# A change to a kernel

A Trainium2 kernel in raw Bass. Each change is traced through the code before it is run; then its result is given, and at the end why.

## The inputs

From the reference program:

~~~python
D_MODEL = 1024
BATCH = 1
SEQ = 512
DEPTH = 2
DEC_BATCH = 8
DEC_SEQ = 8
PAST_LEN = 4096
PAGE_SIZE = 128
N_MIXERS = 2
N_HGRN_LAYERS = (DEPTH + 1) // 2
N_S5_LAYERS = DEPTH // 2
HGRN_HEAD_DIM = 128
HGRN_HEADS = D_MODEL // HGRN_HEAD_DIM
HGRN_CHUNK = 32
S5_GROUP_CH = 16
S5_GROUPS = D_MODEL // S5_GROUP_CH
S5_STATE = 64
S5_DT_MIN = 1e-3
S5_DT_MAX = 1e-1
D_FF = 2816
MACARON_SCALE = 0.5
EPS = 1e-6
GATE_FLOOR = 1e-30
kernel_name = "hgrn2_s5_macaron_hybrid_step"
_drawn_inputs = setup_inputs
def setup_inputs(seed: int = 0) -> dict:
    key = jax.random.key(seed)
    ks = iter(jax.random.split(key, 32))
    f32 = jnp.float32
    def nrm(shape, scale):
        return jax.random.normal(next(ks), shape, f32) * scale
    def gain(shape):
        return 1.0 + nrm(shape, 0.02)
    D, F = D_MODEL, D_FF
    G, GC, P = S5_GROUPS, S5_GROUP_CH, S5_STATE
    H, K = HGRN_HEADS, HGRN_HEAD_DIM
    NA, NB = N_HGRN_LAYERS, N_S5_LAYERS
    return {
        "x_prompt": nrm((BATCH, SEQ, D), 1.0),
        "x_sample": nrm((DEC_BATCH, DEC_SEQ, D), 1.0),
        "state_hgrn": nrm((NA, DEC_BATCH, H, K, K), 0.3),
        "state_s5_re": nrm((NB, DEC_BATCH, G, P), 0.1),
        "state_s5_im": nrm((NB, DEC_BATCH, G, P), 0.1),
        "ln_ffn1": gain((DEPTH, D)),
        "ffn1_w_in": nrm((DEPTH, D, 2 * F), D ** -0.5),
        "ffn1_w_out": nrm((DEPTH, F, D), F ** -0.5),
        "ln_mix": gain((DEPTH, D)),
        "ln_ffn2": gain((DEPTH, D)),
        "ffn2_w_in": nrm((DEPTH, D, 2 * F), D ** -0.5),
        "ffn2_w_out": nrm((DEPTH, F, D), F ** -0.5),
        "hgrn_lb_logits": nrm((DEPTH, D), 0.1),
        "hgrn_w_in": nrm((NA, D, 4 * D), D ** -0.5),
        "hgrn_gnorm": gain((NA, K)),
        "hgrn_w_out": nrm((NA, D, D), D ** -0.5),
        "s5_a_re": -0.5 + nrm((NB, G, P), 0.01),
        "s5_a_im": jnp.pi * jnp.arange(P, dtype=f32) + nrm((NB, G, P), 0.01),
        "s5_log_dt": jax.random.uniform(next(ks), (NB, G), f32, math.log(S5_DT_MIN), math.log(S5_DT_MAX)),
        "s5_b_re": nrm((NB, G, P, GC), (2 * GC) ** -0.5),
        "s5_b_im": nrm((NB, G, P, GC), (2 * GC) ** -0.5),
        "s5_c_re": nrm((NB, G, GC, P), (2 * P) ** -0.5),
        "s5_c_im": nrm((NB, G, GC, P), (2 * P) ** -0.5),
        "s5_d": nrm((NB, D), 1.0),
        "s5_w_glu": nrm((NB, D, 2 * D), D ** -0.5),
        "ln_final": gain((D,)),
    }
def setup_inputs(seed=0):
    import zlib
    import numpy as np
    out = dict(_drawn_inputs(seed))
    spreads = {}
    factors = {'ln_ffn1': 3.681,
     'ln_ffn2': 5.747,
     'hgrn_gnorm': 15.982,
     's5_a_re': 16.727,
     's5_c_re': 24.504,
     's5_c_im': 24.648,
     'ln_final': 7.822}
    for name, (base, spread) in spreads.items():
        noise = np.random.default_rng([zlib.crc32(name.encode()), seed]).standard_normal(out[name].shape)
        drawn = base * np.exp(spread * noise) if base else spread * noise
        out[name] = __import__('jax').numpy.asarray(drawn.astype(out[name].dtype))
    for name, factor in factors.items():
        out[name] = (out[name] * factor).astype(out[name].dtype)
    return out
~~~

## The kernel

This version passes the check below. Parts that the changes do not touch are left out, as marked.

~~~python
from contextlib import ExitStack
import concourse.bass as bass
from concourse import mybir
F32 = mybir.dt.float32
F32R = mybir.dt.float32r
I32 = mybir.dt.int32
U8 = mybir.dt.uint8
ALU = mybir.AluOpType
ACT = mybir.ActivationFunctionType
D_MODEL = 1024
SEQ = 512
DEC_BATCH = 8
DEC_SEQ = 8
D_FF = 2816
HEADS = 8
GROUPS = 64
GROUP_CH = 16
# ... lines 18 to 20 left out
P = 128
SAMPLE = DEC_BATCH * DEC_SEQ
T = SEQ + SAMPLE
HALF = T // 2
T_PAD = SEQ + P
BANK = 512
NK = D_MODEL // P
CHUNKS = SEQ // P
# ... lines 29 to 32 left out
LIFT = 8
BLOCKS = T // LIFT
PROMPT_BLOCKS = SEQ // LIFT
ST = GROUPS // 2
ST_CT = ST // NK
G_CT = GROUPS // NK
UNIT = NK * 2 * P
# ... lines 40 to 42 left out
        self.kind, self.name, self.pairs, self.kt, self.cols = kind, name, pairs, kt, cols
        self.size = kt * cols * P
        self.pair0, self.tile0 = at["pair"], at["tile"]
# ... lines 46 to 51 left out
    at = {"pair": 0, "tile": 0}
# ... lines 53 to 67 left out
        self.eng, self.sem, self.base, self.n = eng, sem, 0, 0
# ... lines 69 to 77 left out
        done, self.base, self.n = self.n, self.base + self.n, 0
        return done
def build_trunk(nc, x_prompt, x_sample, state_hgrn, state_s5_re, state_s5_im, ln_ffn1, ffn1_w_in, ffn1_w_out,
# ... lines 81 to 83 left out
    PH, END = phases()
    place = {"at": nc.sbuf_base + (-nc.sbuf_base) % 64}
    limit = nc.sbuf_usable_end
    def sb(name, shape, dt=F32, at=None):
        size = 1 if dt == U8 else 4
        for n in shape[1:]:
            size *= n
        size += -size % 32
        where = place["at"] if at is None else at
        if at is None:
            place["at"] += size
        assert where + size <= limit, (name, where + size, limit)
        return nc.alloc_sbuf_tensor_at(name, shape, dt, offset=where)
    x = sb("x", [P, NK, T])
    h_at = place["at"]
    h_hi = sb("h_hi", [P, NK, T], F32R)
    h_lo = sb("h_lo", [P, NK, T], F32R)
    w_raw = [sb(f"w_raw{j}", [P, UNIT]) for j in range(2)]
    w_hi = [sb(f"w_hi{j}", [P, UNIT], F32R) for j in range(2)]
    w_lo = [sb(f"w_lo{j}", [P, UNIT], F32R) for j in range(2)]
# ... lines 104 to 106 left out
    ident = sb("ident", [P, P])
    ones = sb("ones", [P, P])
    eps_t = sb("eps_t", [P, 1])
    table = sb("table", [P, 1])
    rows_rs = sb("rows_rs", [P, CHUNKS + 1])
# ... lines 112 to 127 left out
    t_a = sb("t_a", [P, T])
# ... lines 129 to 132 left out
    lam_c = sb("lam_c", [P, 3, ST])
    lam_sc = sb("lam_sc", [P, 24, ST])
# ... lines 135 to 138 left out
    b_blk = sb("b_blk", [P, 2, ST_CT, 2 * GROUP_CH])
    c_in = sb("c_in", [P, 2, 2, STATE])
    c_t = sb("c_t", [P, 2, ST_CT, GROUP_CH])
    start_at = place["at"]
    b_pow = sb("b_pow", [P, 2, ST_CT, LIFT * GROUP_CH])
    c_pow = sb("c_pow", [P, 2, ST_CT, (LIFT + 1) * GROUP_CH])
    p_t1 = sb("p_t1", [P, ST_CT * (LIFT + 1) * GROUP_CH])
# ... lines 146 to 152 stand in the diff
    sq_rows = sb("sq_rows", [P, CHUNKS + 1, D_MODEL], at=g_at + 4 * F_GROUPS[0] * T)
    rs_diag = sb("rs_diag", [P, CHUNKS + 1, P], at=t_at + 8 * T)
# ... lines 155 to 214 left out
    y_rows = sb("y_rows", [P, CHUNKS + 1, D_MODEL], at=g_at)
    vec_rows = sb("vec_rows", [P, P], at=start_at)
    lam_in = sb("lam_in", [P, P], at=start_at + 4 * P)
    m_i = [sb(f"m_i{n}", [P, P], I32, at=mask_at + 4 * P * n) for n in range(4)]
    m_f = [sb(f"m_f{n}", [P, P], F32, at=mask_at + 4 * P * (4 + n)) for n in range(4)]
# ... lines 220 to 226 stand in the diff
        return ctx.enter_context(nc.semaphore(name))
    with ctx:
# ... lines 229 to 234 stand in the diff
        diag_done = sem("diag_done")
        vec_in = sem("vec_in")
        lam_ld = sem("lam_ld")
        consts = sem("consts")
        masks_made = sem("masks_made")
        vec_full = sem("vec_full")
        vec_done = sem("vec_done")
        dt_done = sem("dt_done")
        w_dma = [sem(f"w_dma{j}") for j in range(2)]
        w_hi_done = [sem(f"w_hi_done{j}") for j in range(2)]
        w_ready = [sem(f"w_ready{j}") for j in range(2)]
        full = [sem(f"full{s}") for s in range(2)]
        free = [sem(f"free{s}") for s in range(2)]
        x_full = sem("x_full")
        x_read = sem("x_read")
# ... lines 250 to 253 left out
        norm_full = sem("norm_full")
        sd_done = sem("sd_done")
# ... lines 256 to 270 left out
        kz_done = sem("kz_done")
        wb_st_done = sem("wb_st_done")
        wc_st_done = sem("wc_st_done")
        kz_st_done = sem("kz_st_done")
        wi_st_done = sem("wi_st_done")
# ... lines 276 to 336 left out
        up_at, at = {}, 0
# ... lines 338 to 343 left out
        NORMS = [(COL["ln_ffn1"], 0), (COL["ln_mix"], 1), (COL["ln_ffn2"], 2), (COL["ln_ffn1"] + NK, 3),
                 (COL["ln_mix"] + NK, None), (COL["ln_ffn2"] + NK, 4), (COL["ln_final"], None)]
        MAKES = {("down", ("ffn1_0", 1)): 1, ("hgrn_out", ("hgrn", 0)): 2, ("down", ("ffn2_0", 1)): 3,
                 ("down", ("ffn1_1", 1)): 4, ("glu", ("s5", 0)): 5, ("down", ("ffn2_1", 1)): 6}
        PIECES = {("down", ("ffn1_0", 0)): 0, ("up", ("ffn1_0", 1)): NK // 2}
# ... lines 349 to 354 stand in the diff
            return flat[:, bass.ds(i * w, n * w)]
        def halves(ap):
            return ap.rearrange("p (h t) -> p h t", h=2)
        def pair(s):
# ... lines 359 to 367 stand in the diff
            return ap.rearrange("p (t n) -> p n t", t=LIFT)
        def back_bank(ct):
            return {NK - 2: 4, NK - 1: 6}.get(ct, 2)
        def turned_back(ct):
            return ps[:, back_bank(ct):back_bank(ct) + 2, 0:HALF]
# ... lines 373 to 375 left out
        def _(sp):
            def load_rows(dst, src):
                sp.dma_start(dst, src).then_inc(vec_in, 16)
# ... lines 379 to 404 left out
            def load_pair(ph, i):
                for j in range(2):
                    sp.wait_ge(w_ready[j], i + ph.pair0)
                    sp.wait_ge(begun, 1)
                    dst = w_raw[j][:, 0:ph.size].rearrange("p (a k c) -> p a k c", a=ph.cols, c=P)
                    src = w_source(ph, j, i)
                    if ph.cols == 2:
                        for a in range(2):
                            sp.dma_start(dst[:, a], src[a]).then_inc(w_dma[j], 16)
                    else:
                        for r in range(2):
                            k0, k1 = r * ph.kt // 2, (r + 1) * ph.kt // 2
                            sp.dma_start(dst[:, 0, k0:k1], src[0][:, k0:k1]).then_inc(w_dma[j], 16)
            def load_piece(ct):
# ... lines 419 to 421 left out
                for r, (b_d, c_d) in enumerate(((s5_b_re, s5_c_re), (s5_b_im, s5_c_im))):
                    b_v = b_d[0].rearrange("g p c -> (g p) c").rearrange("(a s q) c -> a q s c", s=ST_CT, q=P)
                    sp.dma_start(b_in[:, r], b_v[ct]).then_inc(pin, 16)
                    c_v = c_d[0].rearrange("g c p -> (g c) p").rearrange("(a q) p -> a q p", q=P)
                    for d in range(2):
                        sp.dma_start(c_in[:, r, d], c_v[ct]).then_inc(pin, 16)
# ... lines 428 to 440 stand in the diff
                sp.dma_start(wc[b][:], wc_d[ct]).then_inc(wy_ld[b], 16)
            def s_load(h, b):
# ... lines 443 to 451 left out
            for ph in PH:
# ... lines 453 to 467 left out
                elif makes_s5:
                    for i in range(ph.pairs):
                        load_pair(ph, i)
                        if i < NK // 2:
# ... lines 472 to 478 stand in the diff
                    sp.wait_ge(ssq_done, 4 * NK)
                    for r, s in enumerate((state_s5_re, state_s5_im)):
# ... lines 481 to 511 left out
            for c in range(CHUNKS + 1):
# ... lines 513 to 516 left out
                else:
                    sp.dma_start(y_sample.rearrange("b t d -> (b t) d"), y_rows[0:SAMPLE, c, :]).then_inc(y_st, 16)
# ... lines 519 to 525 stand in the diff
        def _(pool):
            nc.gpsimd.memset(ident[:], 0.0).then_inc(begun, 1)
            nc.gpsimd.memset(ones[:], 1.0).then_inc(consts, 1)
            nc.gpsimd.memset(eps_t[:], EPS).then_inc(consts, 1)
# ... lines 530 to 534 left out
            nc.gpsimd.memset(kz[:], 0.0).then_inc(s_st[0], 1)
            nc.gpsimd.memset(b_blk[:], 0.0).then_inc(s_st[1], 1)
# ... lines 537 to 544 left out
        def _(act):
            x_v, w = x_prompt[0].rearrange("(c p) d -> p c d", p=P), D_MODEL // 2
            act.dma_start(x_rows[:, 0:CHUNKS, 0:w], x_v[:, :, 0:w]).then_inc(x_in, 16)
            act.dma_start(x_rows[0:SAMPLE, CHUNKS, :], x_sample.rearrange("b t d -> (b t) d")).then_inc(x_in, 16)
            act.dma_start(x_rows[:, 0:CHUNKS, w:], x_v[:, :, w:]).then_inc(x_rest_in, 16)
            lam_rows = s5_a_re[0].rearrange("g p -> (g p)").rearrange("(s q) -> s q", q=P)
            act.dma_start(lam_in[0:ST, :], lam_rows).then_inc(lam_ld, 16)
            lam_rows = s5_a_im[0].rearrange("g p -> (g p)").rearrange("(s q) -> s q", q=P)
            act.dma_start(lam_in[ST:2 * ST, :], lam_rows).then_inc(lam_ld, 16)
            act.dma_start(dt_in[2 * ST:3 * ST, :], s5_log_dt[0].rearrange("(s g) -> s g", g=2)).then_inc(lam_ld, 16)
            def split(ph, j, i, prev, i_prev):
                if prev is not None:
                    if i_prev is None:
                        s, n = prev.last_use(j)
                        act.wait_ge(full[s], n)
                    elif prev.kind == "glu":
                        for s in range(2):
                            act.wait_ge(full[s], i_prev * 2 + (prev.tile0 + j + 1))
                    elif prev.cols == 2:
                        act.wait_ge(full[1], i_prev * 2 + (prev.tile0 + j + 1))
                    else:
                        act.wait_ge(full[j], i_prev + (prev.tile0 + 1))
                act.wait_ge(w_dma[j], i * 32 + (ph.pair0 * 32 + 32))
                nc.scalar.activation(w_hi[j][:, 0:ph.size], w_raw[j][:, 0:ph.size], ACT.Copy).then_inc(w_hi_done[j], 1)
# ... lines 569 to 582 left out
            def norm_tile(r, m, taken):
                gain, fill = NORMS[r]
                act.wait_ge(*taken)
                if r:
                    act.wait_ge(ssq_done, m + (r - 1) * NK)
                act.wait_ge(begun, 1)
                if fill is not None:
                    nc.scalar.activation(cols(h_hi, m), cols(x, m), ACT.Copy, scale=vec[:, bass.ds(m + gain, 1)])\
                        .then_inc(h_hi_done, 1)
                if r:
                    nc.scalar.activation(sq[:], cols(x, m), ACT.Square).then_inc(sq_done, 1)
                if r == len(NORMS) - 1:
                    nc.scalar.activation(cols(y_n, m), cols(x, m), ACT.Copy, scale=vec[:, bass.ds(m + gain, 1)])\
                        .then_inc(yn_done, 1)
            def root(r):
                act.wait_ge(norm_full, r + 1)
                nc.scalar.activation(halves(sq[:]), ps[:, 4:6, 0:HALF], ACT.Sqrt, scale=1.0 / D_MODEL, bias=eps_t[:])\
                    .then_inc(sd_done, 1)
            act.wait_ge(vec_full, 1)
            nc.scalar.activation(vec[:, 0:NVEC], ps[:, 0, 0:NVEC], ACT.Copy).then_inc(vec_done, 1)
            act.wait_ge(vec_done, 1)
            def square_rows(c):
                n = P if c < CHUNKS else SAMPLE
# ... lines 606 to 625 stand in the diff
                ins = nc.scalar.activation(rs_diag[0:n, c, 0:n], ident[0:n, 0:n], ACT.Copy, scale=rows_rs[0:n, c:c + 1])
            ins.then_inc(diag_done, 1)
            def take_rstd():
                act.wait_ge(norm_full, 1)
                nc.scalar.activation(rstd[:, 0:SEQ], ps[:, 4, :], ACT.Copy)
                nc.scalar.activation(rstd[:, SEQ:T], ps[:, 5, 0:SAMPLE], ACT.Copy).then_inc(sd_done, 1)
            def c_piece(ct):
# ... lines 633 to 637 left out
                nc.scalar.activation(o[STATE:P], v[STATE:P, :, 1], ACT.Copy).then_inc(ct_done, 1)
            def store_c(ct):
                act.wait_ge(cpart_done, ct + 1)
                act.wait_ge(begun, 1)
                act.dma_start(wc_d[ct].rearrange("p r s q -> p (r s) q"),
                              c_pow[:, :, :, GROUP_CH:].rearrange("p r s q -> p (r s) q")).then_inc(wc_st_done, 16)
            def store_b_and_taps(ct):
                act.wait_ge(bl_full, ct + 1)
                act.wait_ge(wb_st_done, ct * 16)
                for q in range(2):
                    ins = nc.scalar.activation(wb_st[:, q].rearrange("p s q -> p (s q)"), ps[:, 4 + q, :], ACT.Copy)
                ins.then_inc(wbst_done, 1)
                act.wait_ge(wbst_done, ct + 1)
# ... lines 651 to 664 stand in the diff
                def unit(i, j, last=False):
                    u = i * 2 + (base + j)
                    t = i * 2 + (ph.tile0 + j)
                    piece = ct0 is not None and not last
# ... lines 669 to 675 left out
                    act.wait_ge(free[0], t + 1)
                    act.wait_ge(g_full, u)
                    nc.scalar.activation(t_s[:], t_a[:], ACT.Silu).then_inc(silu_done, 1)
                    act.wait_ge(g_full, u + 1)
                    act.wait_ge(begun, 1)
                    nc.scalar.activation(cols(g_hi, i * 2 + j), t_g[:], ACT.Copy).then_inc(g_hi_done, 1)
# ... lines 682 to 691 left out
            def lift_in(i, j):
# ... lines 693 to 695 left out
                nc.scalar.activation(u_in[j][:], lifted(cols(x, m)), ACT.Copy,
                                     scale=vec[:, bass.ds(m + NORMS[4][0], 1)]).then_inc(u_in_done, 1)
# ... lines 698 to 706 left out
            def take_places(i, j):
                act.wait_ge(t2_full, i * 2 + (j + 1))
                o = u_lift[:, bass.ds(i * (2 * G_CT) + j * G_CT, G_CT), :].rearrange("p g n -> p (g n)")
                nc.scalar.activation(halves(o), ps[:, 6:8, 0:HALF], ACT.Copy).then_inc(t2_read, 1)
# ... lines 711 to 720 left out
            def ffn_down(n, ph):
                r = MAKES.get((ph.kind, ph.name))
                ct0 = PIECES.get((ph.kind, ph.name))
# ... lines 724 to 750 left out
            def hgrn(n_ph, ph):
# ... lines 752 to 760 left out
                def take_turned(m, bank_done, dst, done):
# ... lines 762 to 765 left out
                    nc.scalar.activation(dst[:].rearrange("p c q -> p (c q)"), turned_both, ACT.Copy).then_inc(done, 1)
                def own_values(m):
# ... lines 768 to 770 left out
                    for s in range(DEC_BATCH // 2):
                        ins = nc.scalar.activation(v_seq[0:SAMPLE, s, :], v_tok[0:SAMPLE, CHUNKS, :], ACT.Copy,
                                                   scale=own_half[0:SAMPLE, s:s + 1])
                    ins.then_inc(vseq_done, 1)
                def decayed(m, b, turn):
                    act.wait_ge(s_ld[b], turn * 16 + 16)
                    act.wait_ge(s_st[b], turn * 32 + 1)
# ... lines 778 to 782 left out
                def squares(m):
# ... lines 784 to 787 left out
                    nc.scalar.activation(sq[:, SEQ:T], ps[:, 4, 0:SAMPLE], ACT.Square).then_inc(osq_done, 1)
# ... lines 789 to 792 left out
                def o_high(head):
                    if head is not None:
                        act.wait_ge(og_done, head + 1)
                        act.wait_ge(begun, 1)
                        nc.scalar.activation(cols(o_hi, head), ssq[:], ACT.Copy).then_inc(o_hi_done, 1)
                def step(n, b, m, turn, before, last=False):
# ... lines 799 to 810 left out
                    if before is not None:
                        head_root(before)
# ... lines 813 to 819 stand in the diff
                    if n is not None:
                        if last:
                            split(PH[n_ph + 1], 0, 0, ph, None)
# ... lines 823 to 842 left out
            def s5(n, ph):
                act.wait_ge(norm_full, 5)
# ... lines 845 to 869 left out
                def z_high(ct):
                    act.wait_ge(t3_full, ct + 1)
                    nc.scalar.activation(halves(z_hi[:, ct]), turned_back(ct), ACT.Copy).then_inc(z_hi_done, 1)
# ... lines 873 to 910 left out
            nc.scalar.activation(y_rs[0:SAMPLE, CHUNKS:CHUNKS + 1], ps[0:SAMPLE, 4, CHUNKS:CHUNKS + 1], ACT.Sqrt,
                                 scale=1.0 / D_MODEL, bias=eps_t[0:SAMPLE]).then_inc(rms_root, 1)
# ... lines 913 to 919 left out
        def _(dve):
            link = Chain(dve, dve_link)
            V = nc.vector
            def norm_tile(r, m):
                gain, fill = NORMS[r]
                if fill is not None:
                    dve.wait_ge(h_hi_done, m + (fill * NK + 1))
                    V.scalar_tensor_tensor(out=cols(h_lo, m), in0=cols(x, m), scalar=vec[:, bass.ds(m + gain, 1)],
                                           in1=f32(cols(h_hi, m)), op0=ALU.mult, op1=ALU.subtract).then_inc(h_ready, 1)
                if r:
                    dve.wait_ge(ssq_done, m + (r - 1) * NK)
                    dve.wait_ge(sq_done, m + ((r - 1) * NK + 1))
                    V.tensor_tensor(ssq[:], ssq[:], sq[:], ALU.add).then_inc(ssq_done, 1)
            def rest(ph, j, i):
                dve.wait_ge(w_hi_done[j], i + (ph.pair0 + 1))
                n = ph.size
                V.tensor_tensor(w_lo[j][:, 0:n], w_raw[j][:, 0:n], f32(w_hi[j][:, 0:n]), ALU.subtract)\
                    .then_inc(w_ready[j], 1)
# ... lines 938 to 945 left out
            def clear_ssq(r):
                dve.wait_ge(norm_full, r)
                V.memset(ssq[:], 0.0).then_inc(ssq_zero, 1)
                dve.wait_ge(ssq_zero, r)
            def reciprocal(r):
                dve.wait_ge(sd_done, r + 1)
                if r:
                    V.reciprocal(rstd[:], sq[:]).then_inc(rstd_done, 1)
# ... lines 954 to 975 stand in the diff
            def bounds():
                a0, a1 = vec[:, COL["lb"]:COL["lb"] + NK], vec[:, COL["lb"] + NK:COL["lb"] + 2 * NK]
# ... lines 978 to 1003 left out
            def make_masks():
# ... lines 1005 to 1014 stand in the diff
                link(V.tensor_tensor(v, differ, m_f[1][:], ALU.mult))
                link(V.tensor_tensor(masks[:, 0, :], query, key, ALU.is_equal))
                link(V.tensor_copy(masks_s[:, 0, :], masks[0:SAMPLE, 0, 0:SAMPLE]))
                link(V.tensor_scalar(m_f[2][:], v, float(DEC_SEQ), None, ALU.is_lt))
                for n, half in enumerate(HALVINGS):
                    link(V.tensor_scalar(m_f[3][:], v, float(half), None, ALU.is_ge))
                    link(V.tensor_copy(masks[:, n + 1, :], m_f[3][:]))
                    if n + 1 < SAMPLE_LEVELS:
                        link(V.tensor_tensor(masks_s[:, n + 1, :], m_f[3][0:SAMPLE, 0:SAMPLE],
                                             m_f[2][0:SAMPLE, 0:SAMPLE], ALU.mult))
            def row(k):
                return lam_sc[:, k, :]
# ... lines 1027 to 1033 stand in the diff
                link(exp_of(row(0), ST))
            def lambda_bar():
# ... lines 1036 to 1185 left out
            def ffn_up(n, ph):
                base = up_at[ph.name]
                ct0 = PIECES.get((ph.kind, ph.name))
                if (ph.kind, ph.name) in READS:
                    reciprocal(READS[(ph.kind, ph.name)])
                def unit(i, j, last=False):
# ... lines 1192 to 1194 left out
                    if ct0 is not None and not last:
                        if j == 0:
                            b_part(i + ct0)
# ... lines 1198 to 1204 stand in the diff
                    dve.wait_ge(free[1], t + 1)
                    dve.wait_ge(silu_done, u + 1)
# ... lines 1207 to 1210 left out
                first = 0
                if ph is PH[0]:
# ... lines 1213 to 1230 left out
                    first = 5
                if ph.name == ("ffn1_1", 0):
# ... lines 1233 to 1247 left out
                    unit(3, 1)
                    decay_table()
# ... lines 1250 to 1256 stand in the diff
                    link.n = 0
                    first = 1
                if first < ph.pairs - 1:
                    with dve.Fori(first, ph.pairs - 1) as i:
# ... lines 1261 to 1270 left out
            def down(n, ph):
                r = MAKES.get((ph.kind, ph.name))
                ct0 = PIECES.get((ph.kind, ph.name))
# ... lines 1274 to 1278 left out
                if r == 4:
                    link(V.memset(band[:], 0.0))
                    V.memset(band[:, P - GROUP_CH:P], 1.0).then_inc(band_done, 1)
                scale = 1.0 if ph.kind == "hgrn_out" else 0.5
                def unit(i, j, last=False):
# ... lines 1284 to 1293 left out
                    V.scalar_tensor_tensor(out=halves(cols(x, m)), in0=pair(j), scalar=scale, in1=halves(cols(x, m)),
                                           op0=ALU.mult, op1=ALU.add).then_inc(free[j], 1)
# ... lines 1296 to 1319 left out
            def hgrn(n_ph, ph):
# ... lines 1321 to 1324 left out
                def level(m, b, n):
# ... lines 1326 to 1354 left out
                    if n < SAMPLE_LEVELS:
                        ins = V.copy_predicated(score[0:SAMPLE, SEQ:T], masks_s[:, n, :],
                                                ps[0:SAMPLE, 6 + n % 2, 0:SAMPLE])
# ... lines 1358 to 1364 stand in the diff
                    V.tensor_scalar(f_t[:], f_t[:], GATE_FLOOR, None, ALU.max)
                    V.tensor_scalar(k_t[b][:], k_t[b][:], lb_c[:, bass.ds(n, 1)], None, ALU.mult).then_inc(gates_done, 1)
                def chain(m, b, turn):
# ... lines 1368 to 1370 left out
                    for c in range(1, CHUNKS):
                        decay = e_t[:, 560 + c:561 + c]
                        out = s_chunk[:, c, :] if c < CHUNKS - 1 else s_end[b][:]
                        if c == CHUNKS - 1:
                            dve.wait_ge(s_st[b], turn * 32 + 1)
# ... lines 1376 to 1380 left out
                def tail(m, b):
# ... lines 1382 to 1391 left out
                    V.scalar_tensor_tensor(out=ssq[:, SEQ:T], in0=ps[:, 4, 0:SAMPLE], scalar=gn,
                                           in1=s_g[b][:, SEQ:T], op0=ALU.mult, op1=ALU.mult).then_inc(on_done, 1)
                def invert(head, quarter):
                    if head is not None:
                        dve.wait_ge(osd_done, head + 1)
                        at = slice(quarter * T // 4, (quarter + 1) * T // 4)
                        V.reciprocal(o_rs[:, at], sq[:, at]).then_inc(inv_done, 1)
# ... lines 1399 to 1403 left out
                def o_rest(head):
                    if head is not None:
                        dve.wait_ge(o_hi_done, head + 1)
                        V.tensor_tensor(cols(o_lo, head), ssq[:], f32(cols(o_hi, head)), ALU.subtract).then_inc(o_ready, 1)
# ... lines 1408 to 1488 left out
            def s5(n, ph):
# ... lines 1490 to 1564 left out
                def unit(i, j, last=False):
# ... lines 1566 to 1570 left out
                    dve.wait_ge(free[1], t + 1)
                    V.tensor_tensor(halves(t_a[:]), pair(0), halves(t_s[:]), ALU.mult).then_inc(free[0], 1)
                    dve.wait_ge(free[0], t + 1)
                    x_m = cols(x, m).rearrange("p (n t) -> p n t", t=LIFT)
                    V.tensor_tensor(x_m, x_m, placed(t_a[:]), ALU.add).then_inc(gs_done, 1)
# ... lines 1576 to 1587 left out
            V.reciprocal(y_rs[0:SAMPLE, CHUNKS:CHUNKS + 1], y_rs[0:SAMPLE, CHUNKS:CHUNKS + 1]).then_inc(rms_done, 1)
# ... lines 1589 to 1595 left out
        def _(pe):
            M = nc.tensor
            def turn(out, t, n=P, w=P):
                return M.transpose(out, t, ident[0:n, 0:n])
            def sum_tokens(r):
# ... lines 1601 to 1609 left out
                for h in range(2):
                    ins = M.matmul(ps[:, 4 + h, 0:HALF], ones[:], ssq[:, h * HALF:(h + 1) * HALF], start=True, stop=True)
                ins.then_inc(norm_full, 1)
# ... lines 1613 to 1628 stand in the diff
            def tokens(m):
                b = 4 + 2 * (m % 2)
                if m >= 2:
                    pe.wait_ge(x_read, m - 1)
                for c in range(CHUNKS):
                    turn(ps[:, b, c * P:(c + 1) * P], x_rows[:, c, m * P:(m + 1) * P])
                turn(ps[:, b + 1, 0:SAMPLE], x_rows[0:SAMPLE, CHUNKS, m * P:(m + 1) * P], SAMPLE).then_inc(x_full, 1)
            pe.wait_ge(consts, 3)
            pe.wait_ge(x_in, 32)
# ... lines 1638 to 1663 stand in the diff
                def before(k):
                    pe.wait_ge(h_ready, fill * NK + k + 1)
# ... lines 1666 to 1668 left out
            def ffn_up(ph):
                first = reads_norm(ph) if (ph.kind, ph.name) in READS else None
                ct0 = PIECES.get((ph.kind, ph.name))
                def pair_of(i, j0=0, first=None, piece=ct0 is not None):
                    if piece:
# ... lines 1674 to 1680 stand in the diff
                pair_of(0, int(ph is PH[0]), first)
                if ct0 is None:
# ... lines 1683 to 1694 left out
            def b_turned(ct):
                pe.wait_ge(bpart_done, ct + 1)
                pe.wait_ge(wbst_done, ct)
                for r in range(2):
                    for st in range(ST_CT):
                        ins = turn(ps[:, 4 + r, st * P:(st + 1) * P], b_pow[:, r, st])
                ins.then_inc(bl_full, 1)
# ... lines 1702 to 1714 stand in the diff
            def blocks_first(i, j, early=True):
                pe.wait_ge(u_in_done, i * 2 + (j + 1))
                if j or not isinstance(i, int) or i:
# ... lines 1718 to 1729 left out
            def down(ph):
                ct0 = PIECES.get((ph.kind, ph.name))
# ... lines 1732 to 1769 left out
            def hgrn(ph):
# ... lines 1771 to 1843 left out
                def step(n, b, m, last=False):
                    first = reads_norm(ph) if isinstance(n, int) and n == 0 else None
# ... lines 1846 to 1848 left out
                    done = 0
# ... lines 1850 to 2038 left out
~~~

## The check

Each version is built for the chip and then run in the instruction-level simulator with its race detector on. The run must end, and the outputs must be finite and agree with the reference within bounds. A version can fail by a data race, a semaphore race, a deadlock, NaN or inf, wrong values, a read of memory that it has not written, or a refusal by the build. The simulator fills memory that was never written with NaN and refuses most reads of bytes that still belong to an earlier tile.

## Change 1, to the kernel above

~~~diff
--- before.py
+++ after.py
@@ -146,7 +146,7 @@
     p_t2 = sb("p_t2", [P, ST_CT * (LIFT + 1) * GROUP_CH])
     mask_at = place["at"]
     wb_st = sb("wb_st", [P, 2, ST_CT, P])
-    kz = sb("kz", [2 * GROUP_CH, ST_CT, (2 * LIFT - 1) * GROUP_CH])
+    kz = sb("kz", [P, (2 * LIFT - 1) * GROUP_CH])
     ffn_end = place["at"]
     assert place["at"] <= limit
     x_rows = sb("x_rows", [P, CHUNKS + 1, D_MODEL], at=g_at)
@@ -220,7 +220,7 @@
     ps = nc.alloc_psum_tensor("ps", [P, 8, BANK], F32)
     wb_d = nc.dram_tensor("wb_d", (NK, P, 2, ST_CT, P), F32).ap()
     wc_d = nc.dram_tensor("wc_d", (NK, P, 2, ST_CT, P), F32).ap()
-    kz_d = nc.dram_tensor("kz_d", (NK, 2, GROUP_CH, ST_CT, (2 * LIFT - 1) * GROUP_CH), F32).ap()
+    kz_d = nc.dram_tensor("kz_d", (NK, G_CT, GROUP_CH, (2 * LIFT - 1) * GROUP_CH), F32).ap()
     wi_d = nc.dram_tensor("wi_d", (NK, P, G_CT, P), F32).ap()
     ctx = ExitStack()
     def sem(name):
@@ -229,6 +229,8 @@
         begun = sem("begun")
         x_in = sem("x_in")
         x_rest_in = sem("x_rest_in")
+        first_high = sem("first_high")
+        first_low = sem("first_low")
         rows_sq = sem("rows_sq")
         rows_root = sem("rows_root")
         rows_done = sem("rows_done")
@@ -349,6 +351,8 @@
         READS = {("up", ("ffn1_0", 0)): 0, ("hgrn_in", ("hgrn", 0)): 1, ("up", ("ffn2_0", 0)): 2,
                  ("up", ("ffn1_1", 0)): 3, ("up", ("ffn2_1", 0)): 5}
         Y_BANK = [6, 0, 2, 4, 6]
+        SPARE = 3
+        BROADCAST = 2
         def cols(t, i, n=1):
             flat = t[:].rearrange("p a b -> p (a b)")
             w = t.shape[2]
@@ -359,9 +363,11 @@
             return ps[:, 2 * s:2 * s + 2, 0:HALF]
         def f32(ap):
             return ap.bitcast(F32)
+        def first_read(ph, i):
+            return (ph.kind, ph.name) in READS and isinstance(i, int) and i == 0
         skip_row = lam_sc[:, 16, :]
-        skip_eq = lam_sc[:, 17:19, :].rearrange("p k s -> p (k s)").rearrange("p (s c) -> p s c", c=GROUP_CH)
-        skip_d = lam_sc[:, 0:2, :].rearrange("p k s -> p (k s)").rearrange("p (s c) -> p s c", c=GROUP_CH)
+        skip_eq = lam_sc[:, 17, 0:GROUP_CH]
+        skip_d = lam_sc[:, 0, 0:GROUP_CH]
         def lifted(ap):
             return ap.rearrange("p (n t) -> p t n", t=LIFT)
         def placed(ap):
@@ -428,13 +434,12 @@
             def matrices_stored():
                 sp.wait_ge(wb_st_done, 16 * NK)
                 sp.wait_ge(wc_st_done, 16 * NK)
-                sp.wait_ge(kz_st_done, 32 * NK)
+                sp.wait_ge(kz_st_done, 16 * NK)
             def spread_taps(ct):
                 for t in range(LIFT):
                     at = (LIFT - 1 - t) * GROUP_CH
-                    for g in range(2):
-                        dst = wi_d[ct, t * GROUP_CH:(t + 1) * GROUP_CH].rearrange("c (s g) q -> g c s q", g=2)[g]
-                        sp.dma_start(dst, kz_d[ct, g, :, :, at:at + P]).then_inc(wi_st_done, 16)
+                    src = kz_d[ct, :, :, at:at + P].rearrange("g c q -> c g q")
+                    sp.dma_start(wi_d[ct, t * GROUP_CH:(t + 1) * GROUP_CH], src).then_inc(wi_st_done, 16)
             def load_y_matrices(ct):
                 b = ct % 2
                 sp.dma_start(wi[b][:], wi_d[ct]).then_inc(wy_ld[b], 16)
@@ -472,7 +477,7 @@
                             load_piece(i + PIECES[(ph.kind, ph.name)])
                 elif ph.kind == "glu":
                     load_pair(ph, 0)
-                    sp.wait_ge(wi_st_done, 256 * NK)
+                    sp.wait_ge(wi_st_done, 128 * NK)
                     sp.dma_start(wb[0][:], wb_d[0]).then_inc(wb_ld[0], 16)
                     load_y_matrices(0)
                     sp.dma_start(wb[1][:], wb_d[1]).then_inc(wb_ld[1], 16)
@@ -519,7 +524,7 @@
             sp.wait_ge(y_st, 16 * (CHUNKS + 1))
             sp.wait_ge(f_st, 64)
             matrices_stored()
-            sp.wait_ge(wi_st_done, 256 * NK)
+            sp.wait_ge(wi_st_done, 128 * NK)
             for b in range(2):
                 sp.wait_ge(s_st[b], 32 * HEADS // 2 + 1)
         @block.gpsimd
@@ -606,20 +611,26 @@
                 act.wait_ge(x_rest_in, 16)
                 nc.scalar.activation(sq_rows[0:n, c, :], x_rows[0:n, c, :], ACT.Square,
                                      accum_out=rows_rs[0:n, c:c + 1]).then_inc(rows_sq, 1)
-            for m in range(NK):
-                if m == 2:
-                    split(PH[0], 0, 0, None, None)
-                if m == 5:
-                    split(PH[0], 1, 0, None, None)
+            def first_split():
+                act.wait_ge(w_dma[0], 32)
+                for a, done in enumerate((first_high, w_hi_done[0])):
+                    at = slice(a * UNIT // 2, (a + 1) * UNIT // 2)
+                    nc.scalar.activation(w_hi[0][:, at], w_raw[0][:, at], ACT.Copy).then_inc(done, 1)
+            for m in range(2):
                 norm_tile(0, m, (x_read, m + 1))
-                if 1 <= m <= CHUNKS + 1:
-                    square_rows(m - 1)
-                if m == CHUNKS + 1:
-                    act.wait_ge(rows_sq, CHUNKS + 1)
-                    nc.scalar.activation(rows_rs[:, 0:CHUNKS], rows_rs[:, 0:CHUNKS], ACT.Sqrt, scale=1.0 / D_MODEL,
-                                         bias=eps_t[:])
-                    nc.scalar.activation(rows_rs[0:SAMPLE, CHUNKS:], rows_rs[0:SAMPLE, CHUNKS:], ACT.Sqrt,
-                                         scale=1.0 / D_MODEL, bias=eps_t[0:SAMPLE]).then_inc(rows_root, 1)
+            square_rows(0)
+            first_split()
+            for m in range(2, NK):
+                norm_tile(0, m, (x_read, m + 1))
+                if 4 <= m < 6:
+                    square_rows(m - 3)
+            split(PH[0], 1, 0, None, None)
+            for c in range(3, CHUNKS + 1):
+                square_rows(c)
+            act.wait_ge(rows_sq, CHUNKS + 1)
+            nc.scalar.activation(rows_rs[:, 0:CHUNKS], rows_rs[:, 0:CHUNKS], ACT.Sqrt, scale=1.0 / D_MODEL, bias=eps_t[:])
+            nc.scalar.activation(rows_rs[0:SAMPLE, CHUNKS:], rows_rs[0:SAMPLE, CHUNKS:], ACT.Sqrt, scale=1.0 / D_MODEL,
+                                 bias=eps_t[0:SAMPLE]).then_inc(rows_root, 1)
             act.wait_ge(rows_done, 1)
             for c in range(CHUNKS + 1):
                 n = P if c < CHUNKS else SAMPLE
@@ -651,14 +662,11 @@
                 act.wait_ge(begun, 1)
                 act.dma_start(wb_d[ct], wb_st[:]).then_inc(wb_st_done, 16)
                 act.wait_ge(tap_full, ct + 1)
-                act.wait_ge(kz_st_done, ct * 32)
-                nc.scalar.activation(kz[:, :, P - GROUP_CH:],
-                                     ps[0:2 * GROUP_CH, 6, :].rearrange("p (s q) -> p s q", q=P), ACT.Copy)\
-                    .then_inc(kz_done, 1)
+                act.wait_ge(kz_st_done, ct * 16)
+                nc.scalar.activation(kz[:, P - GROUP_CH:], ps[:, 6, 0:P], ACT.Copy).then_inc(kz_done, 1)
                 act.wait_ge(kz_done, ct + 1)
                 act.wait_ge(begun, 1)
-                for g in range(2):
-                    act.dma_start(kz_d[ct, g], kz[GROUP_CH * g:GROUP_CH * (g + 1)]).then_inc(kz_st_done, 16)
+                act.dma_start(kz_d[ct].rearrange("g c q -> (g c) q"), kz[:]).then_inc(kz_st_done, 16)
             def ffn_up(n, ph):
                 base = up_at[ph.name]
                 ct0 = PIECES.get((ph.kind, ph.name))
@@ -813,7 +821,7 @@
                     if m is not None:
                         act.wait_ge(wb_st_done, 16 * NK)
                         act.wait_ge(wc_st_done, 16 * NK)
-                        act.wait_ge(kz_st_done, 32 * NK)
+                        act.wait_ge(kz_st_done, 16 * NK)
                         take_turned(m, vt_full, v_tok, vtok_done)
                     if last:
                         project_f(n, b)
@@ -954,22 +962,32 @@
                     dve.wait_ge(rstd_done, r)
             def scaled(dst, s):
                 return V.tensor_tensor(halves(dst), pair(s), halves(rstd[:]), ALU.mult)
-            for m in range(NK + 1):
-                if m < NK:
-                    b = 4 + 2 * (m % 2)
-                    dve.wait_ge(x_full, m + 1)
-                    V.tensor_copy(x[:, m, 0:SEQ], ps[:, b, :])
-                    V.tensor_copy(x[:, m, SEQ:T], ps[:, b + 1, 0:SAMPLE]).then_inc(x_read, 1)
-                if m:
-                    norm_tile(0, m - 1)
-                if m == 3:
-                    rest(PH[0], 0, 0)
-                if m == 6:
-                    rest(PH[0], 1, 0)
-                if m == NK - 1:
-                    dve.wait_ge(rows_root, 1)
-                    V.reciprocal(rows_rs[:, 0:CHUNKS], rows_rs[:, 0:CHUNKS])
-                    V.reciprocal(rows_rs[0:SAMPLE, CHUNKS:], rows_rs[0:SAMPLE, CHUNKS:]).then_inc(rows_done, 1)
+            def take_tokens(m):
+                b = 4 + 2 * (m % 2)
+                dve.wait_ge(x_full, m + 1)
+                V.tensor_copy(x[:, m, 0:SEQ], ps[:, b, :])
+                V.tensor_copy(x[:, m, SEQ:T], ps[:, b + 1, 0:SAMPLE]).then_inc(x_read, 1)
+            def first_rest():
+                for a, (high, low) in enumerate(((first_high, first_low), (w_hi_done[0], w_ready[0]))):
+                    at = slice(a * UNIT // 2, (a + 1) * UNIT // 2)
+                    dve.wait_ge(high, 1)
+                    V.tensor_tensor(w_lo[0][:, at], w_raw[0][:, at], f32(w_hi[0][:, at]), ALU.subtract).then_inc(low, 1)
+            take_tokens(0)
+            for m in range(1, 3):
+                take_tokens(m)
+                norm_tile(0, m - 1)
+            take_tokens(3)
+            take_tokens(4)
+            first_rest()
+            for m in range(5, NK):
+                take_tokens(m)
+                norm_tile(0, m - 3)
+            for m in range(NK - 3, NK):
+                norm_tile(0, m)
+            rest(PH[0], 1, 0)
+            dve.wait_ge(rows_root, 1)
+            V.reciprocal(rows_rs[:, 0:CHUNKS], rows_rs[:, 0:CHUNKS])
+            V.reciprocal(rows_rs[0:SAMPLE, CHUNKS:], rows_rs[0:SAMPLE, CHUNKS:]).then_inc(rows_done, 1)
             dve.wait_ge(lam_ld, 48)
             V.tensor_copy(lam_in[2 * ST:3 * ST].rearrange("s (g p) -> s g p", g=2),
                           dt_in[2 * ST:3 * ST].unsqueeze(2).to_broadcast([ST, 2, STATE])).then_inc(dt_done, 1)
@@ -1005,10 +1023,9 @@
                 dve.wait_ge(consts, 8)
                 link(V.tensor_tensor(own_half[:], own_seq[:, 0:DEC_BATCH // 2], own_seq[:, DEC_BATCH // 2:], ALU.add))
                 halved = lam_sc[:, 0:2, :].rearrange("p k s -> p (k s)")
-                of_group = ident[:].rearrange("p (s g c) -> p s g c", g=2, c=GROUP_CH)
                 link(V.tensor_tensor(halved, ident[:, 0:P // 2], ident[:, P // 2:P], ALU.add))
                 link(V.tensor_tensor(skip_row, halved[:, 0:2 * GROUP_CH], halved[:, 2 * GROUP_CH:], ALU.add))
-                link(V.tensor_tensor(skip_eq, of_group[:, :, 0], of_group[:, :, 1], ALU.add))
+                link(V.tensor_tensor(skip_eq, skip_row[:, 0:GROUP_CH], skip_row[:, GROUP_CH:], ALU.add))
                 query, key, differ, v = m_i[0][:], m_i[1][:], m_i[2][:], m_f[0][:]
                 link(V.tensor_tensor(differ, query, key, ALU.bitwise_xor))
                 link(V.tensor_tensor(m_f[1][:], query, key, ALU.is_gt))
@@ -1027,7 +1044,7 @@
             a_re, a_im, dt = (lam_c[:, k, :] for k in range(3))
             def step_sizes():
                 dve.wait_ge(vec_full, 2)
-                link(V.tensor_copy(lam_c[:].rearrange("p k s -> p (k s)"), ps[:, 7, 0:3 * ST]))
+                link(V.tensor_copy(lam_c[:].rearrange("p k s -> p (k s)"), ps[:, 5, P:P + 3 * ST]))
                 link(exp_of(dt, ST))
                 link(V.tensor_tensor(row(0), a_re, dt, ALU.mult))
                 link(V.tensor_tensor(row(1), a_im, dt, ALU.mult))
@@ -1198,7 +1215,7 @@
                         else:
                             c_part(i + ct0)
                     dve.wait_ge(full[0], t + 1)
-                    scaled(t_a[:], 0).then_inc(free[0], 1)
+                    scaled(t_a[:], SPARE if first_read(ph, i) and j else 0).then_inc(free[0], 1)
                     dve.wait_ge(full[1], t + 1)
                     scaled(t_b[:], 1).then_inc(free[1], 1)
                     dve.wait_ge(g_ready, u)
@@ -1250,7 +1267,7 @@
                     first = 4
                 link.settle()
                 at, per = link.base, PIECE_LINKS if ct0 is not None else 0
-                if ct0 is not None:
+                if not first:
                     for j in range(2):
                         unit(0, j)
                     assert link.n == per
@@ -1358,7 +1375,7 @@
                     ins.then_inc(sc_read, 1)
                 def take(dst, s, n, k):
                     dve.wait_ge(full[s], n * 2 + (ph.tile0 + k + 1))
-                    scaled(dst, s).then_inc(free[s], 1)
+                    scaled(dst, SPARE if first_read(ph, n) and (s, k) == (0, 1) else s).then_inc(free[s], 1)
                 def gates(n, b):
                     dve.wait_ge(sig_done, n * 2 + 2)
                     link(V.tensor_scalar(f_t[:], f_t[:], lb_c[:, bass.ds(n, 1)], lb[:, bass.ds(n, 1)], ALU.mult, ALU.add))
@@ -1613,16 +1630,22 @@
             def product(ph, j, a, i, hi, lo, before=None, part=None):
                 k0, k1 = part or (0, ph.kt)
                 s, t = (a, i * 2 + (ph.tile0 + j)) if ph.cols == 2 else (j, i + ph.tile0)
+                spare = first_read(ph, i) and (j, a) == (1, 0)
+                b = SPARE if spare else s
                 if k0 == 0:
-                    pe.wait_ge(w_ready[j], i + (ph.pair0 + 1))
-                    pe.wait_ge(free[s], t)
+                    if ph is PH[0] and (j, a) == (0, 0) and isinstance(i, int):
+                        pe.wait_ge(first_low, 1)
+                    else:
+                        pe.wait_ge(w_ready[j], i + (ph.pair0 + 1))
+                    if not spare:
+                        pe.wait_ge(free[s], t)
                 for k in range(k0, k1):
                     if before is not None:
                         before(k)
                     at = (a * ph.kt + k) * P
                     for n, (w, v) in enumerate(((w_hi, hi), (w_hi, lo), (w_lo, hi))):
                         for h in range(2):
-                            ins = M.matmul(ps[:, 2 * s + h, 0:HALF], w[j][:, at:at + P], v[:, k, h * HALF:(h + 1) * HALF],
+                            ins = M.matmul(ps[:, 2 * b + h, 0:HALF], w[j][:, at:at + P], v[:, k, h * HALF:(h + 1) * HALF],
                                            start=k == 0 and n == 0, stop=k == ph.kt - 1 and n == 2)
                 if k1 == ph.kt:
                     ins.then_inc(full[s], 1)
@@ -1638,26 +1661,26 @@
             tokens(0)
             pe.wait_ge(vec_in, 7 * 16)
             turn(ps[:, 0, 0:NVEC], vec_rows[0:NVEC, :], NVEC).then_inc(vec_full, 1)
-            for m in range(1, NK - 2):
+            for m in range(1, NK - 1):
                 if m == NK // 2:
                     pe.wait_ge(x_rest_in, 16)
                 tokens(m)
             pe.wait_ge(vec_done, 1)
             for m in range(NK):
-                if m < 2:
-                    tokens(NK - 2 + m)
                 for a in range(2):
                     product(PH[0], 0, a, 0, h_hi, h_lo, lambda k: pe.wait_ge(h_ready, k + 1), (m, m + 1))
-                if m == NK - 2:
-                    pe.wait_ge(diag_done, 1)
-                    pe.wait_ge(x_read, NK - 1)
-                    for c in range(CHUNKS):
-                        M.matmul(ps[:, 4, c * P:(c + 1) * P], ones[:], rs_diag[:, c, :], start=True, stop=True)
-                    M.matmul(ps[:, 5, 0:SAMPLE], ones[0:SAMPLE, :], rs_diag[0:SAMPLE, CHUNKS, 0:SAMPLE],
-                             start=True, stop=True).then_inc(norm_full, 1)
-            pe.wait_ge(lam_ld, 48)
-            pe.wait_ge(dt_done, 1)
-            turn(ps[:, 7, 0:3 * ST], lam_in[0:3 * ST, :], 3 * ST).then_inc(vec_full, 1)
+                if m == 0:
+                    tokens(NK - 1)
+            pe.wait_ge(x_read, NK)
+            def broadcast_rows():
+                pe.wait_ge(lam_ld, 48)
+                pe.wait_ge(dt_done, 1)
+                turn(ps[:, 5, P:P + 3 * ST], lam_in[0:3 * ST, :], 3 * ST).then_inc(vec_full, 1)
+                pe.wait_ge(diag_done, 1)
+                for c in range(CHUNKS):
+                    M.matmul(ps[:, 4, c * P:(c + 1) * P], ones[:], rs_diag[:, c, :], start=True, stop=True)
+                M.matmul(ps[:, 5, 0:SAMPLE], ones[0:SAMPLE, :], rs_diag[0:SAMPLE, CHUNKS, 0:SAMPLE],
+                         start=True, stop=True).then_inc(norm_full, 1)
             def reads_norm(ph):
                 r = READS[(ph.kind, ph.name)]
                 fill = NORMS[r][1]
@@ -1674,7 +1697,12 @@
                         c_turned(i + ct0)
                     for j in range(j0, 2):
                         for a in range(2):
-                            product(ph, j, a, i, h_hi, h_lo, first if (j, a) == (0, 0) else None)
+                            if j0 and a == 0:
+                                product(ph, j, a, i, h_hi, h_lo, None, (0, BROADCAST))
+                                broadcast_rows()
+                                product(ph, j, a, i, h_hi, h_lo, None, (BROADCAST, NK))
+                            else:
+                                product(ph, j, a, i, h_hi, h_lo, first if (j, a) == (0, 0) else None)
                     if piece:
                         b_turned(i + ct0)
                         taps(i + ct0)
@@ -1702,13 +1730,14 @@
             def taps(ct):
                 pe.wait_ge(cpart_done, ct + 1)
                 pe.wait_ge(kz_done, ct)
+                strips = [slice(2 * GROUP_CH * st, 2 * GROUP_CH * (st + 1)) for st in range(ST_CT)]
                 def tap(r, st):
-                    return M.matmul(ps[0:2 * GROUP_CH, 6, st * P:(st + 1) * P], b_blk[:, r, st], c_pow[:, r, st, 0:P],
-                                    start=r == 0 and st == 0, stop=r == 1 and st == ST_CT - 1)
+                    return M.matmul(ps[strips[st], 6, 0:P], b_blk[:, r, st], c_pow[:, r, st, 0:P],
+                                    start=r == 0, stop=r == 1)
                 for st in range(ST_CT):
                     tap(0, st)
-                first = ps[0:2 * GROUP_CH, 6, :].rearrange("p (s q) -> p s q", q=P)[:, :, 0:GROUP_CH]
-                M.matmul(first, skip_row, skip_d, start=False, stop=False)
+                for st in range(ST_CT):
+                    M.matmul(ps[strips[st], 6, 0:GROUP_CH], ident[:, strips[st]], skip_d, start=False, stop=False)
                 for st in range(ST_CT):
                     ins = tap(1, st)
                 ins.then_inc(tap_full, 1)
~~~

### Trace

1. Hunks in order.
- SBUF `kz` becomes [128, 240], and DRAM `kz_d` becomes (8, 8, 16, 240).
- New semaphores `first_high` and `first_low`; new constants SPARE=3 (banks 6,7) and BROADCAST=2; new helper `first_read`.
- `skip_eq` and `skip_d` become [P,16].
- SP: `kz_st_done` target 16*NK, `wi_st_done` target 128*NK, and one DMA per t in `spread_taps`.
- ACT prologue is reordered, with a two-half `first_split`; the kz copy is full height with one store; the hgrn wait becomes 16*NK.
- DVE prologue is reordered with `first_rest`; the `skip_eq` formula changes; `step_sizes` reads bank 5 columns 128..223; SPARE is read in `ffn_up` and in hgrn `take`; the `if not first` peel is new.
- PE: spare bank in `product`, `first_low` wait, prologue order, `broadcast_rows` moved into pair 0 and j=1, taps in four strips.

2. Space. Old `kz` took 4*240*4 = 3840 bytes per partition; new takes 960, so the region shrinks. The masks run from mask_at to mask_at+4096, exactly the size of `wb_st` (2*4*128*4 = 4096), so they do not reach `kz`.

3. kz contents. `memset(kz[:])` zeroes all 240 columns on 128 partitions. ACT then writes `kz[:, P - GROUP_CH:]`, columns 112..239, 128 wide, matching `ps[:, 6, 0:P]`. Partition 32*st + 16*g + c is group 2*st+g, channel c. `kz_d[ct]` flattened "(g c) q" uses that order. `spread_taps` reads [16,8,128] as c,g,q into `wi_d[ct, 16 rows]`, [16,8,128]. The old destination split "(s g)", also group 2s+g, so the layout agrees.

4. DMA counts. There is one kz store per ct, +16, so `kz_st_done` waits ct*16 and 16*NK. The spread is 8 DMAs, +128 per ct, so 128*NK. All printed waits match.

5. Taps. Does one strip's start wipe another? `start=r == 0` on strip st clears bank 6 in quadrant st only; per the Trainium skill's PSUM page, the zero region is the bank times the quadrants written. The four strips are four quadrants. The skip matmul has start=False, finds bits set on columns 0..15, and adds. Output partitions 0, 32, 64, 96 are the column tile positions the TensorE page allows; K is 128 throughout, so no two row tiles meet in one bank. The `tap_full` increment sits on the last matmul, and matmuls complete in order.

6. Skip values. `skip_row[p, j]` is 1 where p%32 == j. Adding its two halves gives `skip_eq[p, c]` = 1 where p%16 == c. `ident[:, strips[st]]` as the stationary operand picks rows 32st..32st+31 of `skip_d`, which is D on the right channel, the same values the old (s,c) layout gave. The lines forming `skip_d` from `skip_eq` are left out; both views changed to one shape, [P,16].

7. Prologue, weights. UNIT = 2048, halves of 1024. `product` reads at `(a*8+k)*128`, so a=0 lies in the first half, covered by `first_low`, and a=1 lies in the second, covered by `w_ready[0]` >= 1. DVE waits `first_high` and then `w_hi_done[0]`. SP refills `w_raw[0]` only after `w_ready[0]`, the second DVE instruction of a strict FIFO engine, and `w_hi_done[0]` still counts one per pair.

8. Does the `isinstance(i, int)` test skip `w_ready[0]` on some later integer i? For PH[0], printed calls use i=0. The remaining PE loop for ct0 None is left out. A peeled last pair there would lose its wait, but nothing printed shows one; this stays an open risk.

9. Deadlock trial.
- PE issues tokens 0..6; tokens(6) needs x_read 5, DVE's `take_tokens(4)`, which comes before `first_rest`.
- `norm_tile(0,0)` and `norm_tile(0,1)` on DVE need ACT's first two tiles, which need x_read 1 and 2 and `vec_done`; the vec turn precedes tokens(1).
- ACT then does square_rows(0) (DMA only) and `first_split`. DVE's `first_rest` follows, then take 5 (x_full 6) with norm 2.
- PE product m=0 needs `first_low`, h_ready 1 and w_ready[0]=1, then tokens(7) needs x_read 6, which is take 5.
- take 6 uses tokens(6), already issued; take 7 uses tokens(7). Norms cover 0,1,2,3,4,5,6,7 in order. No cycle.

10. Row sums. ACT squares c=0, then 1 and 2 at m=4,5, then 3 and 4: `rows_sq` reaches 5. The roots follow `split(PH[0], 1, ...)`; DVE does `rest(PH[0],1,0)`, then waits `rows_root`, inverts, and increments `rows_done`; ACT builds `rs_diag`. PE j=1 waits w_ready[1], runs k=0,1, then waits lam_ld, dt_done and diag_done. None depends on PE's unfinished product.

11. Broadcast banks. PE waits x_read 8, so banks 4..7 are evacuated. The broken accumulation lives in banks 6,7; the broadcast writes 4,5, so its starts clear no bits of the group. In bank 5 the lam transpose fills 128..223 and the later matmul 0..63; start clears bits, not data, so the lam values remain.

12. Does DVE's `step_sizes` read of bank 5 meet PE's later write, or ACT's `take_rstd` read? `vec_full` 2 alone does not order either. `ffn_up` for PH[0] first calls `reciprocal(0)`, which waits `sd_done` 1, raised by ACT's second read after `norm_full`. The `step_sizes` call site is left out; inside the PH[0] setup of `ffn_up` (where `first = 5` follows) both are ordered. It is defined after the prologue body, so it does not run before it.

13. Spare counts. PE raises full[0] to 2 without waiting free[0]; DVE reads pair 0 at full 1 and pair 3 at full 2, raising free[0] each time. The next pair's (0,0) waits free[0] >= 2, so both reads precede it, and later bank 6 writes in `taps` come well after. Both sides test int 0: PE has `pair_of(0, ...)`, DVE now peels `unit(0, j)` where `first` is 0. With ct0 None, per = 0, matching a loop body that makes no links, so the assert holds.

14. hgrn. `take` uses SPARE for (s,k) = (0,1), matching (j,a) = (1,0). Scores use banks 6,7 from head 0, in the step with n=1. The PE order inside that step is mostly left out; its n=1 product waits free[0] past both takes. Before the step with n=0, the last bank 6 user is the taps' ACT copy, long before this phase's norm. For `ffn2_0`, `ffn1_1` and `ffn2_1`, earlier bank 6/7 users feed the x tiles whose norm PE waits for.

15. Overlays. `rs_diag`, `x_rows` and `sq_rows` sit under t and g buffers. Their first overwriters need rstd, which follows `norm_full`, after the last PE read of `rs_diag`.

16. Forecast: no fault follows from printed lines. The riskiest new access is the bank 5 lam read beside the broadcast, closed by `dve.wait_ge(sd_done, r + 1)` given the call site; next is the spare pair, closed by `pe.wait_ge(x_read, NK)` and free[0]. If it fails, a race is the likeliest form. A pass is expected.

Verdict before the run: it passes the check (chance of passing: 79 in 100).

### Result

The version passed the check. It also gave the right result on a Trainium2 chip.

## Why change 1 passed

A near version failed with a data race:

~~~text
PsumBankConflict: PSUM bank conflict (core 0): Activation READ(ps) and the earlier PE WRITE(ps) both use PSUM bank 5, partitions 0-31, and nothing orders them: the earlier instruction is PE instruction #155 and engine Activation is only synchronized with PE instructions through #154.
Prior Instruction I-7609 :  PE Matmult wait:S[dt_done]>=1 out=[dt.float32@ps_set+2688:[[4096, 128], [1, 96]]] in=[dt.float32@ident_61_set:[[128, 96], [1, 96]], dt.float32@lam_in_161_set:[[128, 96], [1, 128]]] start_tensor_calc=True stop_tensor_calc=True is_transpose=True tile_size=(128, 128) tile_position=(0, 0)  update:S[vec_full]++1
[cut]
~~~

From that version to this one:

~~~diff
--- before.py
+++ after.py
@@ -1268,5 +1268,5 @@
                 link.settle()
                 at, per = link.base, PIECE_LINKS if ct0 is not None else 0
-                if ct0 is not None:
+                if not first:
                     for j in range(2):
                         unit(0, j)
@@ -1674,4 +1674,7 @@
             pe.wait_ge(x_read, NK)
             def broadcast_rows():
+                pe.wait_ge(lam_ld, 48)
+                pe.wait_ge(dt_done, 1)
+                turn(ps[:, 5, P:P + 3 * ST], lam_in[0:3 * ST, :], 3 * ST).then_inc(vec_full, 1)
                 pe.wait_ge(diag_done, 1)
                 for c in range(CHUNKS):
@@ -1679,7 +1682,4 @@
                 M.matmul(ps[:, 5, 0:SAMPLE], ones[0:SAMPLE, :], rs_diag[0:SAMPLE, CHUNKS, 0:SAMPLE],
                          start=True, stop=True).then_inc(norm_full, 1)
-                pe.wait_ge(lam_ld, 48)
-                pe.wait_ge(dt_done, 1)
-                turn(ps[:, 5, P:P + 3 * ST], lam_in[0:3 * ST, :], 3 * ST).then_inc(vec_full, 1)
             def reads_norm(ph):
                 r = READS[(ph.kind, ph.name)]
~~~

The narrowest place is PSUM bank 5, which now holds both the lam transpose (columns 128..223) and the broadcast row scales (columns 0..63). `take_rstd` on ACT reads that bank after only `act.wait_ge(norm_full, 1)`.

In this version `turn(ps[:, 5, P:P + 3 * ST], ...)` stands before the matmul that carries `.then_inc(norm_full, 1)`. The TensorE page says matmuls, of which a transpose is one, complete in program order. So `norm_full` at 1 covers the transpose too, and no PE write to bank 5 remains when ACT reads.

The near version issued the transpose after that increment. The message names it: PE #155, waiting on `dt_done`, writing 96 columns and raising `vec_full`, while Activation is synchronized only through #154. Disjoint columns do not help. The Trainium skill's PSUM page gives the rule: two engines may not access one bank in one quadrant at the same time. It reports wrong reads and error 1004 when they do.

The other reader, DVE's `step_sizes`, waits `vec_full` 2, which does not cover the broadcast matmul. `reciprocal(0)` with `dve.wait_ge(sd_done, r + 1)` likely covers it, since ACT raises `sd_done` after `norm_full`; the call site is not printed.

The trace in hindsight. Steps 11 and 12 found the deciding bank. Step 11 has the transpose first and "the later matmul 0..63", but uses this only for has_written bits. Step 12 orders DVE's read and ACT's read through `sd_done`. Neither step asks whether ACT's read is ordered behind the PE transpose, which is the pair in the near version's message; the order against `norm_full` closes it.

Left-out lines carry part of step 6 (how `skip_d` is formed), step 8 (PE loop), step 12 (call site), step 14 (hgrn order and earlier bank 6 users) and step 15 (overlay users). The pass settles these for the simulator, including step 8's "open risk"; the correct chip run is separate evidence.

To carry over. When a PE write moves into a PSUM bank and quadrant that another engine reads, with no barrier between the two, check that it is issued no later than a PE matmul, transpose or drain whose semaphore that reader waits on, directly or through another engine, or that PE first waits for the read, even if the columns are disjoint.
